# A change to a kernel

A Trainium2 kernel in raw Bass. Each change is traced through the code before it is run; then its result is given, and at the end why.

## The inputs

From the reference program:

~~~python
D_MODEL = 1024
BATCH = 1
SEQ = 512
DEPTH = 1
HEAD_DIM = 64
N_BRANCHES = 4
BRANCH_WIDTH = D_MODEL // 4
A_HEADS = BRANCH_WIDTH // HEAD_DIM
A_PATTERNS = ((128, 1), (512, 4), (2048, 16))
A_BLOCK = 128
B_HEADS = BRANCH_WIDTH // HEAD_DIM
B_LATENT = D_MODEL // 16
IDX_HEADS = 8
IDX_DIM = 32
TOPK_MAX = 256
TOPK_DIV = 4
Q_BLOCK = 128
C_HEADS = 4
C_KEY_DIM = 32
C_VAL_DIM = BRANCH_WIDTH // C_HEADS
C_GATE_RANK = 16
C_GATE_TAU = 16.0
C_CHUNK = 64
D_HEADS = 4
D_HEAD_SIZE = BRANCH_WIDTH // D_HEADS
D_DECAY_RANK = 16
D_ICLR_RANK = 16
D_GATE_RANK = 32
D_GN_EPS = 64e-5
D_IN_WIDTH = 3 * BRANCH_WIDTH + D_DECAY_RANK + D_ICLR_RANK + D_GATE_RANK
RPB_BUCKETS = 32
RPB_MAX_DIST = 2048
RPB_HEADS = A_HEADS + B_HEADS
MOE_GROUPS = 4
MOE_PER_GROUP = 8
MOE_EXPERTS = MOE_GROUPS * MOE_PER_GROUP
MOE_TOPK = 2
MOE_HIDDEN = 256
DN_ALPHA = (2 * DEPTH) ** 0.25
DN_BETA = (8 * DEPTH) ** -0.25
LN_EPS = 1e-5
IN_WIDTH = sum(w for _, w in IN_SPLITS)
DEPTH_2 = 2
GRID_W = 64
def setup_inputs(seed=0):
    out = dict(first_inputs(seed))
    for name, value in second_inputs(seed + 1).items():
        if name != "x":
            out[name + "_2"] = value
    return out
def setup_inputs(seed=0):
    import zlib
    import numpy as np
    out = dict(_drawn_inputs(seed))
    spreads = {}
    factors = {'b_kv_gain': 3.473,
     'c_norm_gain': 3.212,
     'd_w2': 3.517,
     'd_a0': 3.596,
     'd_k_k': 8.0,
     'd_k_a': 3.297,
     'd_gn_w': 4.162,
     'd_gn_b': 8.0,
     'router_g_bias': 6.278,
     'router_e_bias': 6.493,
     'norm_mem_g_2': 8.0,
     'ret_norm_g_2': 6.73,
     'pool_scale_2': 4.256,
     'na_q_norm_g_2': 8.0,
     'na_k_norm_g_2': 8.0,
     'na_rpb_2': 56.615,
     'mem_q_norm_g_2': 8.0,
     'mem_k_norm_g_2': 8.0,
     'norm_ffn_g_2': 2.965}
    for name, (base, spread) in spreads.items():
        noise = np.random.default_rng([zlib.crc32(name.encode()), seed]).standard_normal(out[name].shape)
        drawn = base * np.exp(spread * noise) if base else spread * noise
        out[name] = __import__('jax').numpy.asarray(drawn.astype(out[name].dtype))
    for name, factor in factors.items():
        out[name] = (out[name] * factor).astype(out[name].dtype)
    return out
~~~

## The kernel

This version passes the check below. Parts that the changes do not touch are left out, as marked.

~~~python
import math
from contextlib import ExitStack, contextmanager
import numpy as np
import concourse.bass as bass
from concourse import mybir
F32 = mybir.dt.float32
F32R = mybir.dt.float32r
ALU = mybir.AluOpType
ACT = mybir.ActivationFunctionType
AX = mybir.AxisListType
SEQ, D, FF, LAYERS, EXPERTS = 512, 1024, 2816, 2, 32
KT = D // 128
# ... lines 13 to 21 left out
FIRST_CHUNKS = 37
MOE_CHUNKS = 3
LAYER_CHUNKS = 66
# ... lines 25 to 28 left out
OVERFLOW = 2 * (-(-(2 * SEQ // (ROWS + 1)) // 2))
# ... lines 30 to 34 left out
RING = 17
# ... lines 36 to 40 left out
EARLY_CHUNKS = len(EARLY) // 2
# ... lines 42 to 48 left out
KEPT = CONST["up_same"]
# ... lines 50 to 59 left out
NA_TABLE = 60
class Kernel:
    def __init__(self, nc, dram):
        self.nc, self.dram, self.tensors = nc, dram, 0
        self.cleared_before, self.stages, self.together = ExitStack(), 0, None
class Order:
    def __init__(self, engine, sem):
        self.engine, self.sem, self.n = engine, sem, 0
# ... lines 68 to 71 left out
class Stream:
    def __init__(self, nc, ctx, dram):
        self.dram = dram
# ... lines 75 to 78 left out
        self.rounded = ctx.enter_context(nc.semaphore("w_rounded"))
        self.split = ctx.enter_context(nc.semaphore("w_split"))
        self.used = ctx.enter_context(nc.semaphore("w_used"))
        self.blocks = 0
# ... lines 83 to 97 left out
    def load(self, sp, upto=None):
# ... lines 99 to 123 left out
    def subtract(self, engine, upto=None):
# ... lines 125 to 146 left out
    def product(self, pe, out, moving, start, stop):
        hi, lo = self.take(pe)
        self.released(pe.matmul(out, hi, moving[0], start=start, stop=False))
        pe.matmul(out, hi, moving[1], start=False, stop=False)
        return pe.matmul(out, lo, moving[0], start=False, stop=stop)
# ... lines 152 to 160 left out
    with memory(k, w_hi=("r", SLOTS, CHUNK), w_lo=("r", SLOTS, CHUNK)) as (k.ws.hi, k.ws.lo):
        yield
@contextmanager
def halves_of_activations(k):
    with memory(k, xh=("r", KT, SEQ), xl=("r", KT, SEQ)) as (k.xh, k.xl):
        yield
class EarlyGates:
    def __init__(self, k, nc, ctx, first_chunk, tiles, banks, out):
# ... lines 169 to 173 left out
        self.rounded = ctx.enter_context(nc.semaphore("gate_rounded"))
        self.split = ctx.enter_context(nc.semaphore("gate_split"))
        self.blocks = self.n_copied = self.n_stored = self.n_rounded = self.n_split = 0
# ... lines 177 to 185 left out
    def prepare(self, act):
        for j in range(self.n_rounded, min(self.tiles, self.n_copied + 2)):
            act.wait_ge(self.loaded[j // 2 % 2], 16 * (j // 4 + 1))
            if j >= 2:
                act.wait_ge(self.made, j - 1)
            act.activation(self.hi[:, j % 2, :], self.part(j), ACT.Copy).then_inc(self.rounded, 1)
            self.n_rounded = j + 1
# ... lines 193 to 215 left out
        end = self.n_copied + n
# ... lines 217 to 232 left out
    def end(self, sp):
        assert self.n_stored == self.tiles
        for s in self.stored:
            sp.wait_ge(s, 8 * self.tiles)
# ... lines 237 to 244 left out
        with together(k, drained=drained), stage(k, *names) as out:
# ... lines 246 to 253 left out
def together(k, drained=False):
    nc = k.nc
    held, sems = ExitStack(), []
    with nc.Block(no_gpsimd_drain=not drained) as block:
        k.together = (block, held, sems)
        yield
        k.together = None
    k.cleared_before.close()
    k.cleared_before = held
    engines = (nc.sync, nc.scalar, nc.vector, nc.tensor, nc.gpsimd)
    for n, s in enumerate(sems):
        engines[n % len(engines)].sem_clear(s)
@contextmanager
def memory(k, **shapes):
    with ExitStack() as ctx:
        out = []
        for name, shape in shapes.items():
            dt = F32
            if shape[0] in ("r", "i"):
                dt, shape = (F32R if shape[0] == "r" else mybir.dt.int32), shape[1:]
            k.tensors += 1
            out.append(ctx.enter_context(k.nc.sbuf_tensor(f"{name}_{k.tensors}", [128, *shape], dt)))
        yield out[0] if len(out) == 1 else out
# ... lines 277 to 284 left out
        k.ws.load(sp, upto=1)
        k.ws.n_loaded = 1
# ... lines 287 to 329 left out
        k.ws.n_split = 1
    return names, dict(sync=sync, scalar=scalar, gpsimd=gpsimd, tensor=tensor, vector=vector)
def project(k, tiles, out, token_major, moving=None, n_moving=SEQ, first=None, aside=None, memory_aside=None,
            order=None, selection=None):
    ws = k.ws
# ... lines 335 to 435 left out
    with memory(k, nrm=((13 if mean else 4), n)) as b:
        yield b[:, 0:2, :], b[:, 0:3, :], b[:, 3, :], b[:, 4, :] if mean else None, b[:, 5:13, :] if mean else None
def norm_programs(k, src, gain, bias, eps, mean, buffers, hi=None, lo=None, out=None, n=SEQ, loads=()):
    ones = const(k, "ones")
    sq, y, rstd, mu, cent = buffers
# ... lines 441 to 471 left out
        act.activation(rstd, rstd, ACT.Exp, scale=-0.5).then_inc(rstd_ready, 1)
# ... lines 473 to 511 left out
    return names, dict(sync=sync, tensor_start=tensor_start, tensor=tensor, scalar=scalar, vector=vector)
def halve_programs(k, gain, wait_tile):
    names = ("tile_rounded", "tile_done")
    def scalar(act, t, tile_rounded, tile_done):
        wait_tile(act, t)
        act.activation(k.xh[:, t, :], k.res[:, t, :], ACT.Identity, scale=gain(t)).then_inc(tile_rounded, 1)
    def vector(dve, t, tile_rounded, tile_done):
        dve.wait_ge(tile_rounded, t + 1)
        dve.scalar_tensor_tensor(k.xl[:, t, :], k.res[:, t, :], gain(t), k.xh[:, t, :].bitcast(F32), ALU.mult,
                                 ALU.subtract).then_inc(tile_done, 1)
    return names, dict(scalar=scalar, vector=vector)
# ... lines 523 to 532 left out
    ws = k.ws
    late = [u for u in range(4 * KT) if u not in early]
    with memory(k, yh=("r", KT, SEQ), yl=("r", KT, SEQ), mh=("r", KT, SEQ), ml=("r", KT, SEQ), sig=(2, SEQ),
                part=(2, SEQ), ahead=(4, SEQ)) as (yh, yl, mh, ml, sig, part, ahead):
# ... lines 537 to 540 left out
        product_names, product = product_programs(k, KT, mh, ml, scale_residual,
                                                  [(len(late) + i) % 4 for i in range(2)])
# ... lines 543 to 680 left out
    ws = k.ws
    bank = [k.bank[b] for b in banks]
# ... lines 683 to 704 left out
    return names, dict(tensor=tensor, vector=vector)
# ... lines 706 to 720 left out
        act.activation(k.rstd, k.rstd, ACT.Exp, scale=-0.5).then_inc(rstd_ready, 1)
# ... lines 722 to 728 left out
    return names, dict(tensor=tensor, scalar=scalar, scalar_end=scalar_end, vector=vector)
# ... lines 730 to 741 left out
    with memory(k, att_p=(6, SEQ), att_s=(6, 4)) as (prob, small), \
# ... lines 743 to 892 left out
                    step(dve.tensor_tensor(y, y, kept["work"][:, p, :], ALU.mult))
# ... lines 894 to 911 left out
                            step(dve.tensor_tensor(p, b, u["bias"], ALU.add))
                            terms = p, u["select"]
                        dve.tensor_tensor_reduce(p, *terms, -u["scale"], LARGEST, ALU.add, ALU.min,
                                                 small[:, i % 6, 0:1]).then_inc(biased, 1)
# ... lines 916 to 946 left out
    return names, dict(loads=loads, loads_end=loads_end, scalar=scalar, tensor=tensor, vector=vector)
# ... lines 948 to 968 left out
        act.activation(total, total, ACT.Exp, scale=-0.5).then_inc(mem_rstd_ready, 1)
# ... lines 970 to 990 left out
    return names, dict(loads=loads, loads_end=loads_end, scalar=scalar, tensor=tensor, tensor_end=tensor_end,
                       vector=vector, vector_end=vector_end)
# ... lines 993 to 995 left out
    with memory(k, hn_sq=(2, SEQ), hn_r=(len(jobs), SEQ)) as (sq, r), \
# ... lines 997 to 1056 left out
    squares, rstd = ckv_work[:, 0, :], ckv_work[:, 1, :]
# ... lines 1058 to 1165 left out
    return names, dict(loads=loads, scalar=scalar, tensor=tensor, vector=vector)
# ... lines 1167 to 1178 left out
        return act.activation(tmp, tmp, ACT.Exp, scale=-1.0)
    def log(act):
        return act.activation(tmp, tmp, ACT.Ln, bias=k.eps[:, 3:4])
# ... lines 1182 to 1185 left out
        last = chunked(cum)[:, :, 63:64].to_broadcast([128, 8, 64])
# ... lines 1187 to 1189 left out
        act.activation(ki, cum, ACT.Exp, scale=-1.0)
# ... lines 1191 to 1197 left out
    return dict(tensor=tensor, absolute=absolute, least=least, exponent=exponent, log=log, sum=total, left=left,
                up_to=up_to, rest=rest, scale=scale)
def mixers_ab(k, pj, av, bias_dram, select, kvt, decays):
    yb = k.yb
    kvt = kvt.rearrange("p (t n) -> p t n", n=128)
    with memory(k, strips=(4, STRIP), moved=(SEQ,)) as (strips, moved):
# ... lines 1204 to 1219 left out
        for i, head in [(i, 2 * pair + half) for pair in range(4) for i in range(4) for half in range(2)]:
# ... lines 1221 to 1230 left out
            units.append(dict(q=q, keys=keys, n=n, scale=0.125, strip=head, values=values, pair=2 * b + h // 2,
                              bias=strips[:, head % 4, 384 - 128 * i:384 - 128 * i + n],
# ... lines 1233 to 1257 left out
    with memory(k, e_tmp=(SEQ,), kut=(4, 128), att=(4, 4, 128), st=(8, 256)) as (tmp, kut, att, st):
# ... lines 1259 to 1329 left out
def mixer_d(k, pj, av, cv, scratch):
# ... lines 1331 to 1345 left out
    with memory(k, tl=(SEQ,), zs=(2, 4)) as (tl, zs):
# ... lines 1347 to 1479 left out
    return dict(y=[k.yb[:, 6, :], k.yb[:, 7, :]], bonus=bonus, gate=ga, weight=lambda p: p1("gn_w", p),
                bias=lambda p: p1("gn_b", p), eps=k.eps[:, 2:3])
def delta_chunks(k, at, bt, kt, rt, vt, btt, ktt, zs, free):
    SETS, LAG = 15, 3
# ... lines 1484 to 1495 left out
    before = lambda c, n: SETS * (c // 2) + n
    taken_before = lambda c, n: len(on_vector) * (c // 2) + sum(m < n for m in on_vector)
    copied_before = lambda c, n: len(on_scalar) * (c // 2) + sum(m < n for m in on_scalar)
    with memory(k, d_own=(9, SEQ), d_r=(2, 256), d_u=(2, 256), d_z=(2, 64)) as (own, rr_all, uu_all, z), \
# ... lines 1500 to 1704 left out
def moe(k, gain1, bias1, gain2, bias2):
    ws = k.ws
    c0 = FIRST_CHUNKS - EARLY_CHUNKS
    expert0 = FIRST_CHUNKS
    assert ws.n_loaded == c0 and ws.n_split == c0 and ws.blocks == 16 * c0
    ws.skipped, ws.limit = EARLY_CHUNKS + EXPERTS * MOE_CHUNKS + LAYERS * MEM_CHUNKS, None
    ws.plan(0)
    ws.to_load = c0 + SLOTS
    ident, ones, up, numbers = const(k, "ident"), const(k, "ones"), const(k, "up"), const(k, "count")
# ... lines 1714 to 1716 left out
    with memory(k, ring=(RING - RELOADED - 4, CHUNK), work=(13 * SEQ,), xt=(3, KT * 128), xtm=(4, D),
# ... lines 1718 to 1763 left out
        squares = [work[:, D * n:D * n + D].rearrange("p (t n) -> p t n", n=128) for n in (2, 3)]
# ... lines 1765 to 1774 left out
        mem_out = [slots[n[1] % RING][:, 0:2 * SEQ] for n in mem_numbers]
        keys_bank, values_bank = (k.bank[6], k.bank[7]), (k.bank[3], k.bank[1])
        logit_rows = nrm[0:36, 6, :]
        halves = [slice(0, SEQ), slice(SEQ, 2 * SEQ)]
        tile = lambda t: slice(128 * t, 128 * t + 128)
# ... lines 1780 to 1785 stand in the diff
                engine.wait_ge(over_in[PASS_CHUNKS * (n % 2) + 2 * part + side], 16 * (n // 2 + 1))
            else:
                own = number(b, part, side)
                loads = sum(PASS_ORDER[c // PASS_CHUNKS][0] == "base" for c in range(own % RING, own + 1, RING))
                engine.wait_ge(chunk_in[own % RING], 16 * loads)
        def wait_used(engine, c):
            b, part = c // PASS_CHUNKS, c % PASS_CHUNKS // 2
            if part < 2:
                engine.wait_ge(g_used, 2 * b + part + 1)
            else:
                engine.wait_ge(y_ready, 2 * b + 2)
        def wait_released(engine, b, part, side):
            if number(b, part, side) >= RING:
                wait_used(engine, number(b, part, side) - RING)
        @block.sync
        def _(sp):
# ... lines 1802 to 1836 left out
            ws.to_load = c0 + SLOTS + 1
            ws.load(sp)
            sp.dma_start(k.par2[:, :], k.dram["params2"][0, :, :]).then_inc(params_in, 16)
# ... lines 1840 to 1846 stand in the diff
            weight_rows = ws.dram.rearrange("c p n -> (c p) n")
# ... lines 1848 to 1892 left out
        def _(pe):
# ... lines 1894 to 1980 left out
            def memory_keys(i, p):
# ... lines 1982 to 1985 left out
                if p:
                    last.then_inc(mem_ready, 1)
            def memory_values(i, q):
# ... lines 1989 to 1992 left out
                if q:
                    last.then_inc(mem_ready, 1)
# ... lines 1995 to 1999 left out
                memory_values(0, q)
# ... lines 2001 to 2013 stand in the diff
                    pe.wait_ge(y_low, PASSES)
                    pe.wait_ge(y_high, PASSES)
                if q == 1:
                    pe.wait_ge(mem_copied, 2)
                if q == 3:
                    pe.wait_ge(mem_copied, 3)
                for t in range(KT):
                    last = pe.transpose(k.bank[2 * q + t // 4][:, tile(t % 4)], xtm[:, q, tile(t)], ident)
# ... lines 2022 to 2033 stand in the diff
                act.wait_ge(rows_turned, n + 1)
                act.activation(xtm[:, n // 2, halves[n % 2]], k.bank[2 + n % 2][:, :], ACT.Copy).then_inc(rows_out, 1)
            def rows_low(b):
# ... lines 2037 to 2039 left out
                act.activation(xt[:, b % 3, halves[0]], k.bank[2][:, :], ACT.Copy).then_inc(x_low, 1)
            def y_out_low(b):
# ... lines 2042 to 2044 left out
                act.activation(y_rows[b % 2][:, 0:SEQ], k.bank[4][:, :], ACT.Copy).then_inc(y_low, 1)
# ... lines 2046 to 2048 left out
            act.activation(logit_rows, k.bank[4][0:36, :], ACT.Identity, bias=route_bias).then_inc(logits_copied, 1)
# ... lines 2050 to 2057 left out
            for u, c in enumerate(grid_order):
# ... lines 2059 to 2061 left out
                act.dma_start(k.grid_dram[:, SEQ * c:SEQ * c + SEQ], grid_rows[u][0:n_grid, :]).then_inc(grid_stored, 16)
# ... lines 2063 to 2073 left out
            def rows_to_features(q):
                act.wait_ge(back_turned, 2 * q + 1)
                for t in range(4):
# ... lines 2077 to 2098 stand in the diff
                act.wait_ge(rstd_done, 4 * q + 1)
                act.activation(rstd, rstd, ACT.Exp, scale=-0.5).then_inc(rstd_done, 1)
                act.wait_ge(rstd_done, 4 * q + 2)
                act.activation(shift, mean, ACT.Copy, scale=rstd).then_inc(rstd_done, 1)
                act.wait_ge(rstd_done, 4 * q + 3)
                act.activation(shift, shift, ACT.Copy, scale=-1.0).then_inc(rstd_done, 1)
                act.wait_ge(rstd_done, 4 * q + 4)
# ... lines 2106 to 2117 stand in the diff
            step = Order(dve, order)
# ... lines 2119 to 2213 left out
            blocks = numbers[:, 0:OVERFLOW].rearrange("p (b e) -> p b e", e=1).to_broadcast([128, OVERFLOW, 32])
# ... lines 2215 to 2245 left out
            def rows_to_features(q):
# ... lines 2247 to 2250 left out
                last.then_inc(res_ready2, 1)
            for q in range(4):
# ... lines 2253 to 2256 left out
                for half in range(2):
                    step(dve.bn_stats(stats[:, q, 6 * half:6 * half + 6], xtm[:, q, halves[half]]))
                dve.bn_aggr(moments[:, q, 0:2], stats[:, q, :]).then_inc(summed_y, 1)
# ... lines 2260 to 2266 stand in the diff
    assert ws.blocks == 16 * chunk0 and ws.to_split == chunk0 + 10
    heads = [(pj[:, T2[n] + p, :], par(g)) for n, g in (("nq", "naq"), ("nk", "nak"), ("mq", "memq")) for p in range(2)]
    heads.append((mk[:, :, :].rearrange("p a n -> p (a n)"), par("memk")))
    eighth = (0, 1, 4, 5)
    first_turn, last_turn = T2["rq"], T2["rq"] + 3
    tables = k.dram["tables"]
    at = 2 * SEQ + 2 * STRIP
    sq, r = k.yb[:, 0:2, :], k.yb[:, 2:4, :]
    cos, sin, turned = (k.yb[:, j, :] for j in (4, 5, 6))
    rotate, blk = const(k, "rotate"), const(k, "blk64")
# ... lines 2277 to 2286 stand in the diff
                   "pool_ready", "pool_product", "pool_scaled", "rows_ready", "rows_copied", "factors_turned",
                   "grid_in", "vector_order", *half_names) as (
                block, mats_in, mem_in, tables_in, strips_in, share_in,
                product_ready, product_copied, head_squared, head_summed, head_log, head_rstd, head_done,
                rotated, rotated_read, abs_ready, exp_ready, gamma_ready, powers_ready, decays_ready,
                pool_ready, pool_product, pool_scaled, rows_ready, rows_copied, factors_turned, grid_in, order,
# ... lines 2293 to 2300 stand in the diff
                    tables_in, 16)
                sp.dma_start(k.mats2[:, :], k.dram["mats2"][i, :, :]).then_inc(mats_in, 16)
                sp.dma_start(work[:, 0:2 * STRIP], tables[:, 2 * SEQ:at]).then_inc(strips_in, 16)
                ws.load(sp)
                for dst, src in grid_loads:
# ... lines 2306 to 2312 stand in the diff
            def _(pe):
# ... lines 2314 to 2319 left out
                def rotation(t):
                    pe.wait_ge(product_copied, t + 1)
# ... lines 2322 to 2325 left out
                for j in range(T2_TILES):
                    if j >= 4:
# ... lines 2328 to 2340 stand in the diff
                                                const(k, "ident"))
# ... lines 2342 to 2350 left out
                for m in range(2):
                    if m:
                        pe.wait_ge(product_copied, T2_TILES)
                    else:
                        pe.wait_ge(rotated_read, 4)
                    for t in range(KT):
# ... lines 2357 to 2363 left out
                        still = [(k.xh[:, t, 128 * q:128 * q + 128], k.xl[:, t, 128 * q:128 * q + 128]) for q in range(4)]
                        last = ws.product_tm(pe, [k.bank[4 - 4 * m + q][:, 0:256] for q in range(4)], still, 2, t == 0,
                                             t == KT - 1)
# ... lines 2367 to 2379 stand in the diff
                        if j >= 2:
# ... lines 2381 to 2383 left out
                        act.activation(sq[:, j % 2, :], heads[j][0], ACT.Square).then_inc(head_squared, 1)
                    if j == 0:
                        act.wait_ge(abs_ready, 1)
                        act.activation(lgam[:, 1, :], lgam[:, 1, :], ACT.Exp, scale=-1.0).then_inc(exp_ready, 1)
                        act.wait_ge(exp_ready, 1)
                        act.activation(lgam[:, 1, :], lgam[:, 1, :], ACT.Ln, bias=k.eps[:, 3:4]).then_inc(gamma_ready, 1)
                    if 1 <= j <= len(heads):
# ... lines 2391 to 2394 left out
                        if t in eighth:
                            act.activation(r[:, t % 2, :], k.bank[4 + t % 2][:, :], ACT.Ln, scale=1.0,
                                           bias=k.eps[:, 5:6]).then_inc(head_log, 1)
                        else:
                            act.activation(r[:, t % 2, :], k.bank[4 + t % 2][:, :], ACT.Ln, scale=1.0 / 64,
                                           bias=eps).then_inc(head_log, 1)
# ... lines 2401 to 2412 left out
            def _(dve):
# ... lines 2414 to 2437 left out
                def pool_sums(p):
# ... lines 2439 to 2446 left out
                    if p == 0:
# ... lines 2448 to 2461 stand in the diff
                        step(dve.tensor_scalar(lgam[:, 2, :], g, 0.0, None, ALU.min))
                    if j == 1:
                        dve.wait_ge(gamma_ready, 1)
                        step(dve.tensor_tensor(lgam[:, 2, :], lgam[:, 2, :], lgam[:, 1, :], ALU.subtract))
# ... lines 2466 to 2492 left out
    return dict(decays_ready=decays_ready, pool_scaled=pool_scaled, rows_copied=rows_copied, grid_in=grid_in)
# ... lines 2494 to 2497 left out
def retention(k, pj, rv, decays, prepared):
    with memory(k, wsc=(2, 4, SEQ)) as wsc:
        with stage(k, "scores_ready", "scores_used", "out_ready", "out_copied", "silu_done") as (
# ... lines 2501 to 2509 left out
            def _(pe):
                for t in range(10):
                    if t < 8:
                        p, j = divmod(t, 4)
                        if t == 0:
                            pe.wait_ge(prepared["pool_scaled"], 2)
                        if t >= 2:
                            pe.wait_ge(scores_used, 2 * t - 2)
                        for half in range(2):
                            rows = slice(64 * half, 64 * half + 64)
                            pe.matmul(score_bank(2 * t + half)[:, :], pj[rows, T2["rk"] + p, 128 * j:128 * j + 128],
                                      pj[rows, T2["rq"] + p, :], start=True, stop=True).then_inc(scores_ready, 1)
                    if t >= 2:
                        p, j = divmod(t - 2, 4)
                        if t == 2:
                            pe.wait_ge(prepared["rows_copied"], 2)
                        pe.wait_ge(scores_used, 2 * (t - 2) + 2)
                        for half in range(2):
                            rows = slice(64 * half, 64 * half + 64)
                            h = 2 * p + half
                            last = pe.matmul(out_bank(h)[rows, :], rv[:, j, 64 * h:64 * h + 64],
                                             wsc[:, half, j, :], start=j == 0, stop=j == 3)
                        last.then_inc(out_ready, 1)
            @block.vector
            def _(dve):
                dve.wait_ge(prepared["decays_ready"], 4)
                for u in range(16):
                    t, half = divmod(u, 2)
                    p, j = divmod(t, 4)
                    h = 2 * p + half
# ... lines 2540 to 2545 left out
                for p in range(2):
                    dve.wait_ge(out_ready, 4 * p + 4)
                    for half in range(2):
                        rows = slice(64 * half, 64 * half + 64)
                        dve.tensor_copy(k.yb[rows, p, :], out_bank(2 * p + half)[rows, :]).then_inc(out_copied, 1)
    return out_copied
def grid_bias_loads(bias, grid_dram, i):
    out = []
    for half in range(2):
        for h in range(4):
# ... lines 2556 to 2562 stand in the diff
            pj, rv, nv, mk, mv):
# ... lines 2564 to 2570 stand in the diff
                for q, h in order:
                    rows = slice(64 * (h % 2), 64 * (h % 2) + 64)
                    cols = slice(128 * q, 128 * q + 128)
                    b = bias[:, h, 7 - 2 * q:15 - 2 * q, :].rearrange("p r c -> p (r c)")
                    units.append(dict(q=pj[rows, T2["nq"] + h // 2, cols], keys=pj[rows, T2["nk"] + h // 2, :],
                                      n=SEQ, scale=1.0, bias=b, select=None, strip=None, rows=rows, cols=cols,
                                      values=[nv[:, j, 64 * h:64 * h + 64] for j in range(4)], pair=h // 2))
                for q, h in order:
                    rows = slice(64 * (h % 2), 64 * (h % 2) + 64)
                    cols = slice(128 * q, 128 * q + 128)
                    units.append(dict(q=pj[rows, T2["mq"] + h // 2, cols], keys=mk[rows, h // 2, :], n=256,
                                      scale=1.0, bias=None, select=None, strip=None, rows=rows, cols=cols,
                                      values=[mv[:, j, 64 * h:64 * h + 64] for j in range(2)], pair=2 + h // 2))
                attention(k, units, [k.yb[:, 4 + p, :] for p in range(4)],
                          work[:, :].rearrange("p (a n) -> p a n", n=SEQ), first_score_bank=4,
# ... lines 2586 to 2604 stand in the diff
    units = 4 * KT
    ffn_bank = lambda j, m: k.bank[4 + 2 * (j % 2) + m]
    with memory(k, ha=("r", nf, SEQ), hb=("r", nf, SEQ)) as (fh, fl):
        yh, yl, mh, ml = fh[:, 0:KT, :], fh[:, KT:2 * KT, :], fl[:, 0:KT, :], fl[:, KT:2 * KT, :]
        sig, part, silu = k.yb[:, 0:3, :], k.yb[:, 3:5, :], k.yb[:, 5:7, :]
# ... lines 2610 to 2623 left out
        root_names, root = root_programs(k, eps, part, k.bank[2])
# ... lines 2625 to 2628 left out
        with stage(k, "gate_ready", "gate_scaled", "sigmoid_ready", "branch_ready", "banks_free", "branch_rounded",
# ... lines 2630 to 2636 left out
            out_sems, root_sems, down_sems, end_sems, tile_sems, next_sems = (
                sems[e - n:e] for e, n in zip(ends, cuts))
            out_added, down_added = out_sems[2], down_sems[2]
            log_ready, rstd_ready = root_sems[3], root_sems[4]
            halves = halve_programs(k, gain, lambda engine, t: engine.wait_ge(out_added, t + 1))[1]
# ... lines 2642 to 2735 left out
            def _(dve):
# ... lines 2737 to 2778 left out
                if out is None:
                    dve.wait_ge(params_in, 16)
                for dt in range(KT):
                    down["vector"](dve, dt, *down_sems)
                    if out is None:
                        end_root["vector"](dve, dt, *end_sems)
                        next_halves["vector"](dve, dt, *next_sems)
    def sum_squares(pe):
        pe.wait_ge(log_ready, 1)
# ... lines 2788 to 2794 stand in the diff
    with stage(k) as (block,):
        @block.sync
        def _(sp):
            for c in (end + 1, end + 2):
                sp.wait_ge(ws.loaded[c % SLOTS], 16 * (c // SLOTS + 1))
def build(nc, dram):
    with ExitStack() as ctx:
        k = Kernel(nc, dram)
        ctx.callback(lambda: k.cleared_before.close())
        k.bank = [ctx.enter_context(nc.psum_tensor(f"bank{b}", [128, 512], F32)) for b in range(8)]
        k.ws = Stream(nc, ctx, dram["weights"])
        k.gathered = [ctx.enter_context(nc.semaphore(f"gathered{n}")) for n in range(3)]
        k.over_in = [ctx.enter_context(nc.semaphore(f"over_in{n}")) for n in range(2 * PASS_CHUNKS)]
        k.scattered = [ctx.enter_context(nc.semaphore(f"scattered{n}")) for n in range(2)]
        k.res, k.consts, k.par1, k.par2, k.mats1, k.mats2, k.eps = ctx.enter_context(memory(
            k, res=(KT, SEQ), consts=(KEPT,), par1=(P1_COLS,), par2=(P2_COLS,), mats1=(512,), mats2=(256,), eps=(6,)))
# ... lines 2811 to 2814 left out
        k.grid_dram = nc.dram_tensor("grid_bias", (LAYERS * NA_TABLE, 4096), F32, kind="Internal").ap()
# ... lines 2816 to 2821 left out
        k.ws.limit = PROJECT_CHUNKS
        k.rstd = k.mats1[:, 0:SEQ]
        with halves_of_activations(k), memory(k, yb=(KT, SEQ), first_consts=(CONSTS - KEPT,)) as (k.yb, k.first_consts):
# ... lines 2825 to 2850 left out
            gate_sems.close()
        with memory(k, before_halves=(RELOADED, CHUNK)) as k.before_halves:
# ... lines 2853 to 2864 stand in the diff
    return w.reshape(k // 128, 128, f // 128, 128).transpose(2, 0, 1, 3).reshape(-1, 128, 128)
# ... lines 2866 to 2882 left out
def weight_stream(v):
# ... lines 2884 to 2906 left out
    for l in range(LAYERS):
        w2 = v["w_in_2"][l]
        sec = [w2[:, 256 * n:256 * n + 256] for n in range(9)]
        rq, rk, rv, rg, pv, nq, nk, nv, mq = sec
# ... lines 2911 to 2962 left out
def layer_tables():
# ... lines 2964 to 2969 left out
    behind = np.maximum(384 + p - x, 0).astype(np.float32)
# ... lines 2971 to 3044 left out
def kernel(**inputs):
# ... lines 3046 to 3049 left out
    dram = {k: nc.dram_tensor(k, x.shape, F32, kind="ExternalInput").ap() for k, x in arrays.items()}
    dram["outT"] = nc.dram_tensor("outT", (128, 8, SEQ), F32, kind="ExternalOutput").ap()
# ... lines 3052 to 3055 left out
~~~

## The check

Each version is built for the chip and then run in the instruction-level simulator with its race detector on. The run must end, and the outputs must be finite and agree with the reference within bounds. A version can fail by a data race, a semaphore race, a deadlock, NaN or inf, wrong values, a read of memory that it has not written, or a refusal by the build. The simulator fills memory that was never written with NaN and refuses most reads of bytes that still belong to an earlier tile.

## Change 1, to the kernel above

~~~diff
--- before.py
+++ after.py
@@ -1780,6 +1780,42 @@
         side_rows = [slice(ROWS * s, ROWS * s + ROWS) for s in range(2)]
         columns_of = lambda t, side: slice(128 * t + ROWS * side, 128 * t + ROWS * side + ROWS)
         column = [n if kind == "base" else BASE_PASSES + n for kind, n in PASS_ORDER]
+        def square(act, q):
+            act.wait_ge(res_ready, q + 1)
+            act.wait_ge(res_ready2, q + 1)
+            if q >= 2:
+                act.wait_ge(square_used, q - 1)
+            act.activation(squares[q % 2], k.res[:, :, tile(q)], ACT.Square).then_inc(squared_rows, 1)
+        def memory_out(act, n):
+            i, part = divmod(n, 2)
+            act.wait_ge(mem_ready, n + 1)
+            act.activation(mem_out[i][:, halves[part]], (keys_bank, values_bank)[part][i][:, :], ACT.Copy).then_inc(
+                mem_copied, 1)
+        def sum_squares(pe, q):
+            pe.wait_ge(squared_rows, q + 1)
+            if q == 0:
+                pe.wait_ge(res_ready, 1)
+            for t in range(KT):
+                last = pe.matmul(k.bank[0][:, tile(q)], ones, squares[q % 2][:, t, :], start=t == 0, stop=t == KT - 1)
+            last.then_inc(square_used, 1)
+        def last_squares(act):
+            square(act, 3)
+            memory_out(act, 3)
+        def root_of_sum(act):
+            act.wait_ge(square_used, 4)
+            act.activation(k.rstd, k.bank[0][:, :], ACT.Ln, scale=1.0 / D, bias=k.eps[:, 1:2]).then_inc(log_ready, 1)
+            act.wait_ge(log_ready, 1)
+            act.activation(k.rstd, k.rstd, ACT.Exp, scale=-0.5).then_inc(log_ready, 1)
+        def wait_rows(engine, t):
+            if t == 0:
+                engine.wait_ge(params_in, 16)
+                engine.wait_ge(res_ready, 4)
+            if t == 4:
+                engine.wait_ge(res_ready2, 4)
+        def wait_memory(engine):
+            engine.wait_ge(mem_stored, 16 * LAYERS)
+        def wait_bank(engine):
+            engine.wait_ge(mem_copied, 2 * LAYERS)
         def wait_chunk(engine, b, part, side):
             kind, n = PASS_ORDER[b]
             if kind == "over":
@@ -1840,7 +1876,6 @@
             for i in range(LAYERS):
                 sp.wait_ge(mem_copied, 2 * i + 2)
                 sp.dma_start(k.kv_dram[i, :, :], mem_out[i]).then_inc(mem_stored, 16)
-            sp.wait_ge(params_in, 16)
             sp.wait_ge(mem_stored, 16 * LAYERS)
         @block.gpsimd
         def _(pool):
@@ -2001,13 +2036,6 @@
             pe.wait_ge(mem_in[1], 48)
             memory_keys(1, 0)
             behind = [lambda: memory_keys(1, 1), lambda: memory_values(1, 0), lambda: memory_values(1, 1)]
-            def sum_squares(q):
-                pe.wait_ge(squared_rows, q + 1)
-                if q == 0:
-                    pe.wait_ge(res_ready, 1)
-                for t in range(KT):
-                    last = pe.matmul(k.bank[0][:, tile(q)], ones, squares[q % 2][:, t, :], start=t == 0, stop=t == KT - 1)
-                last.then_inc(square_used, 1)
             for q in range(4):
                 pe.wait_ge(normed, q + 1)
                 if q == 0:
@@ -2022,12 +2050,11 @@
                     if t % 4 == 3:
                         last.then_inc(back_turned, 1)
                 if q:
-                    sum_squares(q - 1)
+                    sum_squares(pe, q - 1)
                 if q == 1:
                     pe.wait_ge(res_ready2, 1)
-                if q < 3:
-                    behind[q]()
-            sum_squares(3)
+                if q != 2:
+                    behind[min(q, 2)]()
         @block.scalar
         def _(act):
             def rows_back(n):
@@ -2077,22 +2104,12 @@
                     last = act.activation(k.res[:, t, tile(q)], k.bank[2 * q][:, tile(t)], ACT.Identity, scale=gain2(t),
                                           bias=bias2(t))
                 last.then_inc(res_ready, 1)
-                act.wait_ge(res_ready, q + 1)
-                act.wait_ge(res_ready2, q + 1)
-                if q >= 2:
-                    act.wait_ge(square_used, q - 1)
-                act.activation(squares[q % 2], k.res[:, :, tile(q)], ACT.Square).then_inc(squared_rows, 1)
-            def memory_out(n):
-                i, part = divmod(n, 2)
-                act.wait_ge(mem_ready, n + 1)
-                act.activation(mem_out[i][:, halves[part]], (keys_bank, values_bank)[part][i][:, :], ACT.Copy).then_inc(
-                    mem_copied, 1)
             act.preload_act_table_set("natural_log_exp_and_others")
-            memory_out(0)
-            memory_out(1)
+            memory_out(act, 0)
+            memory_out(act, 1)
             for q in range(4):
                 if q == 2:
-                    memory_out(2)
+                    memory_out(act, 2)
                 mean, rstd, shift = moments[:, q, 0:1], moments[:, q, 2:3], moments[:, q, 3:4]
                 act.wait_ge(summed_y, q + 1)
                 act.activation(rstd, moments[:, q, 1:2], ACT.Ln, bias=k.eps[:, 4:5]).then_inc(rstd_done, 1)
@@ -2106,12 +2123,8 @@
                 act.activation(xtm[:, q, :], xtm[:, q, :], ACT.Identity, scale=rstd, bias=shift).then_inc(normed, 1)
                 if q:
                     rows_to_features(q - 1)
+                    square(act, q - 1)
             rows_to_features(3)
-            memory_out(3)
-            act.wait_ge(square_used, 4)
-            act.activation(k.rstd, k.bank[0][:, :], ACT.Ln, scale=1.0 / D, bias=k.eps[:, 1:2]).then_inc(log_ready, 1)
-            act.wait_ge(log_ready, 1)
-            act.activation(k.rstd, k.rstd, ACT.Exp, scale=-0.5).then_inc(log_ready, 1)
         @block.vector
         def _(dve):
             norm["vector"](dve, *norm_sems)
@@ -2260,7 +2273,10 @@
                 if q:
                     rows_to_features(q - 1)
             rows_to_features(3)
-def prepare(k, i, par, eps, pj, rv, nv, mk, mv, work, lgam, rcol, grid_loads, merged=None):
+    return dict(rstd_ready=(log_ready, 2), sum_squares=lambda pe: sum_squares(pe, 3), last_squares=last_squares,
+                root=root_of_sum, wait_rows=wait_rows, wait_memory=wait_memory, wait_bank=wait_bank,
+                halves_done=None, first_bank=2)
+def prepare(k, i, par, eps, pj, rv, nv, mk, mv, work, lgam, rcol, grid_loads, before):
     ws = k.ws
     ws.plan(KT * T2_TILES + 4 * KT)
     chunk0 = ws.n_split - 1
@@ -2277,10 +2293,11 @@
     n_pad = SEQ + 16
     share = k.yb[:, 0:2, :]
     decays = decay_strips(k, pj, work)
+    product_bank = lambda j: k.bank[(j + before["first_bank"]) % 4]
     with memory(k, region=(4 * n_pad,)) as region:
         padded = region[:, 0:2 * n_pad].rearrange("p (a n) -> p a n", n=n_pad)
         sums = region[:, 2 * n_pad:4 * n_pad].rearrange("p (a n) -> p a n", n=n_pad)
-        half_names, halves = halve_programs(k, lambda t: par("mix", t), lambda engine, t: None)
+        half_names, halves = halve_programs(k, lambda t: par("mix", t), before["wait_rows"])
         with stage(k, "mats_in", "mem_in", "tables_in", "strips_in", "share_in",
                    "product_ready", "product_copied", "head_squared", "head_summed", "head_log", "head_rstd", "head_done",
                    "rotated", "rotated_read", "abs_ready", "exp_ready", "gamma_ready", "powers_ready", "decays_ready",
@@ -2293,8 +2310,7 @@
                 *half_sems):
             @block.sync
             def _(sp):
-                if merged:
-                    sp.wait_ge(merged["rstd_ready"], 1)
+                sp.wait_ge(*before["rstd_ready"])
                 sp.dma_start(mk[:, :, :].rearrange("p a n -> p (a n)"), k.kv_dram[i, :, 0:SEQ]).then_inc(mem_in, 16)
                 sp.dma_start(mv[:, :, :].rearrange("p a n -> p (a n)"), k.kv_dram[i, :, SEQ:2 * SEQ]).then_inc(mem_in, 16)
                 sp.dma_start(k.yb[:, 4:6, :], tables[:, 0:2 * SEQ].rearrange("p (a n) -> p a n", n=SEQ)).then_inc(
@@ -2306,7 +2322,7 @@
                     sp.dma_start(dst, src).then_inc(grid_in, 16)
             @block.gpsimd
             def _(pool):
-                if i == 0:
+                if not before["halves_done"]:
                     pool.wait_ge(half_sems[1], KT)
                 ws.subtract(pool)
             @block.tensor
@@ -2328,13 +2344,14 @@
                         pe.wait_ge(product_copied, j - 3)
                     for t in range(KT):
                         if j == 0:
-                            pe.wait_ge(merged["halves_done"] if merged else half_sems[1], t + 1)
-                        last = ws.product(pe, k.bank[j % 4][:, :], (k.xh[:, t, :], k.xl[:, t, :]), t == 0, t == KT - 1)
+                            pe.wait_ge(before["halves_done"] or half_sems[1], t + 1)
+                        last = ws.product(pe, product_bank(j)[:, :], (k.xh[:, t, :], k.xl[:, t, :]), t == 0, t == KT - 1)
                     last.then_inc(product_ready, 1)
-                    if merged and j == 0:
-                        merged["sum_squares"](pe)
-                    if merged and j == 1:
-                        pe.wait_ge(merged["rstd_ready"], 1)
+                    if j == 0:
+                        before["sum_squares"](pe)
+                    if j == 1:
+                        pe.wait_ge(*before["rstd_ready"])
+                        before["wait_bank"](pe)
                     if j == 2:
                         for q in range(4):
                             last = pe.transpose(k.bank[7][:, 128 * q:128 * q + 128], k.rstd[:, 128 * q:128 * q + 128],
@@ -2367,13 +2384,13 @@
                     last.then_inc(rows_ready, 1)
             @block.scalar
             def _(act):
-                act.preload_act_table_set("natural_log_exp_and_others")
-                if i == 0:
+                if not before["halves_done"]:
                     for t in range(KT):
                         halves["scalar"](act, t, *half_sems)
+                before["last_squares"](act)
                 ws.round(act, chunk0 + 1)
-                if merged:
-                    merged["root"](act)
+                before["root"](act)
+                before["wait_memory"](act)
                 for j in range(T2_TILES):
                     if j < len(heads):
                         act.wait_ge(product_copied, j + 1)
@@ -2448,14 +2465,14 @@
                         dve.wait_ge(share_in, 16)
                     step(dve.tensor_tensor(sums[:, p, 0:SEQ], sums[:, p, 0:SEQ], share[:, p, :], ALU.mult))
                     dve.tensor_tensor(sums[:, p, 0:SEQ], sums[:, p, 0:SEQ], pv, ALU.subtract).then_inc(pool_ready, 1)
-                if i == 0:
+                if not before["halves_done"]:
                     for t in range(KT):
                         halves["vector"](dve, t, *half_sems)
-                if merged:
-                    dve.wait_ge(merged["rstd_ready"], 1)
+                dve.wait_ge(*before["rstd_ready"])
+                before["wait_memory"](dve)
                 for j in range(T2_TILES):
                     dve.wait_ge(product_ready, j + 1)
-                    dve.tensor_tensor(pj[:, j, :], k.bank[j % 4][:, :], k.rstd, ALU.mult).then_inc(product_copied, 1)
+                    dve.tensor_tensor(pj[:, j, :], product_bank(j)[:, :], k.rstd, ALU.mult).then_inc(product_copied, 1)
                     if j == 0:
                         step(dve.tensor_scalar(lgam[:, 0, :], g, -1.0, None, ALU.mult))
                         dve.tensor_tensor(lgam[:, 1, :], lgam[:, 0, :], g, ALU.max).then_inc(abs_ready, 1)
@@ -2556,7 +2573,7 @@
             src = bass.AP(tensor=grid_dram.tensor, offset=(NA_TABLE * i + 15 * h) * 4096, ap=[[64, 64], [4096, 15], [1, 64]])
             out.append((bias[64 * half:64 * half + 64, h, half:half + 15, :], src))
     return out
-def mix(k, i, merged):
+def mix(k, i, before, between):
     par = lambda n, j=0: k.par2[:, P2[n] + j:P2[n] + j + 1]
     eps = k.eps[:, 1:2]
     with memory(k, pj2=(T2_TILES, SEQ), rv=(4, 256), nv=(4, 256), mk=(2, 256), mv=(2, 256)) as (
@@ -2564,7 +2581,8 @@
         with memory(k, work=(2048,), lgam=(3, 8), rcol=(4,)) as (work, lgam, rcol):
             with memory(k, na_bias=(4, 16, 64)) as bias:
                 prepared = prepare(k, i, par, eps, pj, rv, nv, mk, mv, work, lgam, rcol,
-                                   grid_bias_loads(bias, k.grid_dram, i), merged)
+                                   grid_bias_loads(bias, k.grid_dram, i), before)
+                between()
                 retained = retention(k, pj, rv, decay_strips(k, pj, work), prepared)
                 units = []
                 order = [(q, 2 * pair + half) for pair in range(2) for q in range(4) for half in range(2)]
@@ -2586,19 +2604,27 @@
                           biases_in=(prepared["grid_in"], 128),
                           kept=dict(ready=(retained, 4), rows=[k.yb[:, p, :] for p in range(2)], gain=lambda p: par("ret", p), eps=eps,
                                     gate=lambda p: pj[:, T2["rg"] + p, :], work=pj[:, T2["pv"]:T2["pv"] + 2, :]))
-def layers(k, c0):
+def layers(k, first_mixer_end):
     col = lambda n: lambda t: k.par2[:, P2[n] + t:P2[n] + t + 1]
     def end(i):
         out = k.dram["outT"] if i == LAYERS - 1 else None
-        merged = merge_and_feed_forward(k, col("ffn"), col("mix"), k.eps[:, 1:2], k.dram["params2"][i + 1, :, :], out)
-        assert k.ws.blocks == 16 * (c0 + (i + 1) * LAYER_CHUNKS)
-        return merged
-    with together(k):
-        mix(k, 0, None)
-    for i in range(1, LAYERS):
-        with together(k):
-            mix(k, i, end(i - 1))
-    end(LAYERS - 1)
+        return merge_and_feed_forward(k, col("ffn"), col("mix"), k.eps[:, 1:2], k.dram["params2"][i + 1, :, :], out)
+    with ExitStack() as joint:
+        joint.enter_context(together(k, drained=True))
+        before = first_mixer_end()
+        def close():
+            joint.pop_all().close()
+            joint.enter_context(together(k))
+        with halves_of_activations(k), memory(k, layer_yb=(KT, SEQ)) as k.yb:
+            c0 = k.ws.blocks // 16
+            mix(k, 0, before, close)
+            close()
+            for i in range(1, LAYERS):
+                mix(k, i, end(i - 1), lambda: None)
+                close()
+            end(LAYERS - 1)
+            assert k.ws.blocks == 16 * (c0 + LAYERS * LAYER_CHUNKS)
+    return c0
 def merge_and_feed_forward(k, gain, next_gain, eps, next_params, out):
     ws = k.ws
     nf = FF // 128
@@ -2788,7 +2814,9 @@
         end_root["tensor"](pe, *end_sems)
     def root_of_sum(act):
         end_root["scalar_end"](act, *end_sems)
-    return dict(halves_done=next_sems[1], rstd_ready=end_sems[4], sum_squares=sum_squares, root=root_of_sum)
+    nothing = lambda *_: None
+    return dict(halves_done=next_sems[1], rstd_ready=(end_sems[4], 1), sum_squares=sum_squares, last_squares=nothing,
+                root=root_of_sum, wait_rows=nothing, wait_memory=nothing, wait_bank=nothing, first_bank=0)
 def drain_weights(k, c0):
     ws = k.ws
     end = c0 + LAYERS * LAYER_CHUNKS
@@ -2853,12 +2881,8 @@
             pass
         ctx.enter_context(halves_of_weights(k))
         par = lambda n, j: k.par1[:, P1[n] + j:P1[n] + j + 1]
-        moe(k, lambda t: par("ln_g", t), lambda t: par("ln_b", t), lambda t: par("ln_g", 8 + t),
-            lambda t: par("ln_b", 8 + t))
-        ctx.enter_context(halves_of_activations(k))
-        c0 = k.ws.blocks // 16
-        with memory(k, layer_yb=(KT, SEQ)) as k.yb:
-            layers(k, c0)
+        c0 = layers(k, lambda: moe(k, lambda t: par("ln_g", t), lambda t: par("ln_b", t), lambda t: par("ln_g", 8 + t),
+                                   lambda t: par("ln_b", 8 + t)))
         drain_weights(k, c0)
 def fm_blocks(w):
     k, f = w.shape
~~~

### Trace

**1. Hunks in order.**
- `moe` helpers: `square`, `memory_out`, `sum_squares`, `last_squares` and `root_of_sum` become closures taking an engine. New `wait_rows`, `wait_memory`, `wait_bank`.
- SP in `moe`: drops `sp.wait_ge(params_in, 16)`.
- PE in `moe`: `behind` runs at q = 0, 1, 3. `sum_squares(3)` leaves. Touches banks 0 and 1, `squared_rows`, `square_used`, `mem_ready`.
- ACT in `moe`: `square(q-1)` follows `rows_to_features(q-1)`. Square 3, `memory_out(3)` and the root leave.
- `moe` returns a dict. `prepare` takes `before`; product banks become `(j + first_bank) % 4`.
- `prepare` on SP, Pool, PE, ACT, DVE: waits and calls taken from `before`.
- `mix`: calls `between()` after `prepare`, before `retention`.
- `layers`: wraps `moe` and layer 0's `prepare` in one `together(k, drained=True)`, and closes and reopens `together` at set points.
- `merge_and_feed_forward` returns the same dict shape; `build` passes `moe` as a lambda.

**2. The params wait.** SP's wait is gone. In `prepare`, `wait_rows(engine, 0)` waits `params_in` 16 on ACT before `gain(0)`. DVE's `xl` instruction waits `tile_rounded` t+1, incremented by that ACT instruction, so the par2 reads of the halves follow the DMA.

**3. Residual rows.** Does ACT read `k.res` before it is whole? `res_ready` rises once per q, and 4 is awaited at t = 0. Tiles 4 to 7 are DVE's, and `res_ready2` 4 is awaited at t = 4. Both are end values, so each column is complete when rounded.

**4. Squares.** ACT q = 1 squares row 0 and q = 3 squares row 2 after `square_used` 1. `last_squares` squares row 3 after `square_used` 2, which means `sum_squares(1)` has finished with `squares[1]`. PE does `sum_squares(0)`, `(1)`, `(2)` at q = 1, 2, 3, and `(3)` after product 0. TensorE matmuls start and complete in program order, so the count is sound.

**5. Can the new order cycle inside the first block?** PE q = 0 runs `memory_keys(1, 1)`, giving `mem_ready` 3, which ACT needs at q = 2. PE q = 3 needs `mem_copied` 3, already copied then. PE q = 3 transposes, sums row 2 (ACT squared it before `rows_to_features(3)`), then runs `memory_values(1, 1)`, which provides `mem_ready` 4 for `memory_out(3)`. ACT rounds the halves, squares row 3, copies memory, rounds weights, then the root waits `square_used` 4. PE product 0 precedes `sum_squares(3)` and needs the halves and the chunk already split (`chunk0 = ws.n_split - 1`). The printed waits contain no loop.

**6. Banks.** With `first_bank=2`, j = 0, 1, 2, 3 use banks 2, 3, 0, 1. Banks 2 and 3 held q = 1's transposes, whose readers are covered by the `res_ready` and `res_ready2` waits behind `tile_done` 8. Bank 0 is read by the root's Ln; PE waits `(log_ready, 2)` after j = 1. Bank 1 holds the memory values; `wait_bank` requires `mem_copied` 4 before j = 2. A `start=True` on tile 3 of bank 0 clears written-bits of the bank, as the Trainium skill's PSUM page states, but keeps data, and tiles 0 to 2 are finished groups. Banks hold.

**7. SBUF reuse.** `moe`'s memory is released in Python before its last uses, so `xh`, `xl`, `layer_yb` and `pj2` may lie over `ring`, `work` and the slots. Writes to `pj` wait `log_ready` 2 and `mem_stored` 32; SP's loads follow the same root wait. The `xh` and `xl` writes come earlier, and PE's late `memory_values(1, 1)` may still be reading its weights. `RELOADED` and the memory slot numbers are left out, so overlap there cannot be decided.

**8. The split of the blocks.** `close()` does `joint.pop_all().close()`, which ends the first `together`, then enters a new one. For layer 0 it is passed as `between`:

`prepared = prepare(...)`, `between()`, `retained = retention(k, pj, rv, ..., prepared)`.

Before the change all stages of `mix(k, 0, None)` stood in one `together`. What happens to the semaphores now? The end of `together` reads:

`for n, s in enumerate(sems): engines[n % len(engines)].sem_clear(s)`

The list is the `sems` placed in `k.together = (block, held, sems)`. The lines of `stage` that fill it are left out; `prepare`'s semaphores come from `stage`, and `held` with `sems` exists to keep and then clear the semaphores of the stages joined.

**9. What `retention` waits on.**
- DVE's first instruction: `dve.wait_ge(prepared["decays_ready"], 4)`.
- PE at t = 0: `pe.wait_ge(prepared["pool_scaled"], 2)`.
- PE at t = 2: `pe.wait_ge(prepared["rows_copied"], 2)`.

All increments of these three belong to `prepare`, in the closed block. By hand: at that block's end `pool_scaled` = 2 and `decays_ready` = 4; the clears set them to 0; the new block starts; nothing in it increments them. PE waits for 2 on a semaphore at 0. `attention` adds `biases_in=(prepared["grid_in"], 128)`, likewise incremented only by the closed block's DMAs.

**10. Is there a guard?** Does `k.cleared_before` postpone the clear? No: it postpones releasing the handles (`k.cleared_before = held`), while the `sem_clear` loop runs at once. Does `retention` skip the waits when blocks differ? Its printed lines put no condition on these waits but on `t`.

**11. Hang or race?** The clears are spread over five engines, and no printed barrier follows them. A wait on one engine may therefore be unordered with a clear on another, which is also a semaphore race. Each engine, however, issues its own share of clears before its part of the new block, so shares of nearly equal length finish close together, ahead of or around the first waits. A wait placed after its clear can never be met. Four semaphores are affected; one late wait suffices to stop the run.

**12. Later blocks.** The `close()` after layer 0 leaves `before` unused by then. For layer 1, `end(0)` and `mix(k, 1, ...)` share one `together`, and `between` is `lambda: None`, so its sems live on. Only layer 0 is cut between producer and waiter.

**13. Weighing.** The undecided overlap of step 7 is only possible. The cut in steps 8 and 9 is certain in structure: waits for 2 and 4 on counters returned to 0 with no later increment. The expected result is a stop in layer 0's `retention`, PE on `pool_scaled` and DVE on `decays_ready`; the second possibility is a detector report of the clear against the wait.

Verdict before the run: it deadlocks (chance of passing: 8 in 100).

### Result

The version failed with a semaphore race.

~~~text
SemaphoreRace: SP (I-9756) clears semaphore 128:grid_in_13 from 128 to 0 but is not ordered after these increments of it, which may then land after it:
  SP (I-8719) (incremented it to 16)
  SP (I-8720) (incremented it to 32)
  SP (I-8721) (incremented it to 48)
  SP (I-8722) (incremented it to 64)
  SP (I-8723) (incremented it to 80)
  SP (I-8724) (incremented it to 96)
  SP (I-8725) (incremented it to 112)
  SP (I-8726) (incremented it to 128)
~~~

## Trying a fix

Step 9 found the cut: layer 0 has no wait for `grid_in` 128 before the close, so SP's clear (I-9756) is unordered after I-8719 to I-8726. Its four exported semaphores need their waits before the close and none after. Moving those waits keeps the block split.

~~~diff
--- before.py
+++ after.py
@@ -2321,4 +2321,9 @@
                 for dst, src in grid_loads:
                     sp.dma_start(dst, src).then_inc(grid_in, 16)
+                if i == 0:
+                    sp.wait_ge(decays_ready, 4)
+                    sp.wait_ge(pool_scaled, 2)
+                    sp.wait_ge(rows_copied, 2)
+                    sp.wait_ge(grid_in, 128)
             @block.gpsimd
             def _(pool):
@@ -2529,5 +2534,5 @@
                     if t < 8:
                         p, j = divmod(t, 4)
-                        if t == 0:
+                        if t == 0 and prepared:
                             pe.wait_ge(prepared["pool_scaled"], 2)
                         if t >= 2:
@@ -2539,5 +2544,5 @@
                     if t >= 2:
                         p, j = divmod(t - 2, 4)
-                        if t == 2:
+                        if t == 2 and prepared:
                             pe.wait_ge(prepared["rows_copied"], 2)
                         pe.wait_ge(scores_used, 2 * (t - 2) + 2)
@@ -2550,5 +2555,6 @@
             @block.vector
             def _(dve):
-                dve.wait_ge(prepared["decays_ready"], 4)
+                if prepared:
+                    dve.wait_ge(prepared["decays_ready"], 4)
                 for u in range(16):
                     t, half = divmod(u, 2)
@@ -2583,5 +2589,5 @@
                 prepared = prepare(k, i, par, eps, pj, rv, nv, mk, mv, work, lgam, rcol,
                                    grid_bias_loads(bias, k.grid_dram, i), before)
-                between()
+                prepared = between(prepared)
                 retained = retention(k, pj, rv, decay_strips(k, pj, work), prepared)
                 units = []
@@ -2602,5 +2608,5 @@
                 attention(k, units, [k.yb[:, 4 + p, :] for p in range(4)],
                           work[:, :].rearrange("p (a n) -> p a n", n=SEQ), first_score_bank=4,
-                          biases_in=(prepared["grid_in"], 128),
+                          biases_in=(prepared["grid_in"], 128) if prepared else (retained, 4),
                           kept=dict(ready=(retained, 4), rows=[k.yb[:, p, :] for p in range(2)], gain=lambda p: par("ret", p), eps=eps,
                                     gate=lambda p: pj[:, T2["rg"] + p, :], work=pj[:, T2["pv"]:T2["pv"] + 2, :]))
@@ -2613,5 +2619,5 @@
         joint.enter_context(together(k, drained=True))
         before = first_mixer_end()
-        def close():
+        def close(prepared=None):
             joint.pop_all().close()
             joint.enter_context(together(k))
@@ -2621,5 +2627,5 @@
             close()
             for i in range(1, LAYERS):
-                mix(k, i, end(i - 1), lambda: None)
+                mix(k, i, end(i - 1), lambda prepared: prepared)
                 close()
             end(LAYERS - 1)
~~~

SP now sees all four final counts before the first block ends, and layer 0's `retention` no longer waits on cleared semaphores. `attention` gets `(retained, 4)`, a count it already awaits through `kept`. Layer 1 keeps its waits. The risk lies in left-out lines: another use of `prepared`, a different reading of `biases_in`, or a further semaphore or buffer conflict after the split. The first block had already run up to its clears, so a pass is likelier than not. Chance of passing: 73 in 100.

The patched version passed the check.

The run confirms the repair in the simulator; the patched version was not run on a chip. The patch cures the fault. It gives up the overlap of layer 0's bias loads with `retention`. "Its four exported semaphores need their waits before the close" goes too far: the message names only `grid_in`, and no run shows that SP's other three waits are needed. Putting `(retained, 4)` in `biases_in` leaned on left-out lines of `attention`.

## Why change 1 failed

The rule is the message's own: a clear must be ordered after the increments it wipes out. The Trainium skill's DMA page supports it, since only the full count shows that a DMA's data landed. Before the change, `prepare` and attention shared one `together`, so attention's wait through `biases_in` came before the clears.

A chip could be harmed too: a late completion could raise the semaphore after its clear. Likely also, attention's wait for 128 would stay unmet (not run).

The trace in hindsight. Step 9 came nearest, but treated the DMAs' increments as finished when the clear runs. Step 11 then asked only whether a wait races a clear, never whether an increment does. The printed code showed the gap: after `sp.dma_start(dst, src).then_inc(grid_in, 16)` SP has no wait, and the consumer of `grid_in` stands beyond `between()`. Listing, for each DMA semaphore of `prepare`, who awaits it before `close()` would have shown it.

The cut of step 8 was the right place. The hang of steps 9 and 13 is a separate fault, later than the reported clear and not run; the patched version has removed it, since layer 0's `prepared` becomes `None`, which the guards in `retention` and the choice of `biases_in` test. Step 13 ranked that hang first, so the verdict named the wrong class; the race it allowed for second was the clear against a wait, not against the increments.

To carry over. When a change moves a block's end, and with it the semaphore clears, between an increment and its only wait, check that each clear is ordered after every increment of its semaphore, which for DMAs issued from SP, like `grid_in`'s, takes a wait that proves the full count. Then look also at the waits left on the far side.
